# A change to a kernel

A Trainium2 kernel in raw Bass. Each change is traced through the code before it is run; then its result is given, and at the end why.

## The inputs

From the reference program:

~~~python
D_MODEL = 1024
BATCH = 1
SEQ = 512
DEPTH = 2
DEC_BATCH = 8
DEC_SEQ = 16
PAST_LEN = 256
CHUNK = 64
Q_BLOCK = 128
D_PLE = 256
N_HEADS_A = 8
QK_NOPE = 64
QK_ROPE = 32
V_HEAD = 64
KV_LORA = 128
Q_LORA = 256
WIDTH_A = N_HEADS_A * V_HEAD
CONV_CH = D_MODEL // 2
CONV_W = 31
CONV_STATE = CONV_W - 1
D_MIX = WIDTH_A + CONV_CH
D_IN = Q_LORA + KV_LORA + QK_ROPE + WIDTH_A + 2 * CONV_CH + CONV_CH
ROPE_THETA = 10000.0
ATTN_SCALE = (QK_NOPE + QK_ROPE) ** -0.5
EPS = 1e-6
NEG_INF = -1e30
kernel_name = "hymba_mla_conformer_stream_step"
_drawn_inputs = setup_inputs
def setup_inputs(seed: int = 0) -> dict:
    key = jax.random.key(seed)
    ks = jax.random.split(key, 24)
    f32 = jnp.float32
    def nrm(k, shape, scale=1.0):
        return jax.random.normal(k, shape, f32) * scale
    def gain(k, shape):
        return 1.0 + 0.05 * jax.random.normal(k, shape, f32)
    return {
        'x_prompt': nrm(ks[0], (BATCH, SEQ, D_MODEL)),
        'x_sample': nrm(ks[1], (DEC_BATCH, DEC_SEQ, D_MODEL)),
        'cache_ckv': nrm(ks[2], (DEPTH, DEC_BATCH, PAST_LEN, KV_LORA)),
        'cache_krope': nrm(ks[3], (DEPTH, DEC_BATCH, PAST_LEN, QK_ROPE)),
        'state_conv': nrm(ks[4], (DEPTH, DEC_BATCH, CONV_STATE, CONV_CH), 0.5),
        'p_prompt': nrm(ks[5], (DEPTH, BATCH, SEQ, D_PLE)),
        'p_sample': nrm(ks[6], (DEPTH, DEC_BATCH, DEC_SEQ, D_PLE)),
        'ln_in': gain(ks[7], (DEPTH, D_MODEL)),
        'w_in': nrm(ks[8], (DEPTH, D_MODEL, D_IN), D_MODEL ** -0.5),
        'ln_q': gain(ks[9], (DEPTH, Q_LORA)),
        'w_q_b': nrm(ks[10], (DEPTH, Q_LORA, N_HEADS_A * (QK_NOPE + QK_ROPE)), Q_LORA ** -0.5),
        'ln_kv': gain(ks[11], (DEPTH, KV_LORA)),
        'w_kv_b': nrm(ks[12], (DEPTH, KV_LORA, N_HEADS_A * (QK_NOPE + V_HEAD)), KV_LORA ** -0.5),
        'conv_w': nrm(ks[13], (DEPTH, CONV_W, CONV_CH), CONV_W ** -0.5),
        'conv_b': nrm(ks[14], (DEPTH, CONV_CH), 0.01),
        'ln_conv_g': gain(ks[15], (DEPTH, CONV_CH)),
        'ln_conv_b': nrm(ks[16], (DEPTH, CONV_CH), 0.01),
        'ln_out_a': gain(ks[17], (DEPTH, WIDTH_A)),
        'ln_out_c': gain(ks[18], (DEPTH, CONV_CH)),
        'w_out': nrm(ks[19], (DEPTH, D_MIX, D_MODEL), D_MIX ** -0.5),
        'w_pe': nrm(ks[20], (DEPTH, D_PLE, D_MODEL), D_PLE ** -0.5),
        'ln_pg': gain(ks[21], (DEPTH, D_MODEL)),
        'w_pg': nrm(ks[22], (DEPTH, D_MODEL, D_MODEL), D_MODEL ** -0.5),
        'ln_f': gain(ks[23], (D_MODEL,)),
    }
def setup_inputs(seed=0):
    import zlib
    import numpy as np
    out = dict(_drawn_inputs(seed))
    spreads = {}
    factors = {'conv_b': 3.813, 'ln_conv_b': 7.398, 'ln_pg': 5.656}
    for name, (base, spread) in spreads.items():
        noise = np.random.default_rng([zlib.crc32(name.encode()), seed]).standard_normal(out[name].shape)
        drawn = base * np.exp(spread * noise) if base else spread * noise
        out[name] = __import__('jax').numpy.asarray(drawn.astype(out[name].dtype))
    for name, factor in factors.items():
        out[name] = (out[name] * factor).astype(out[name].dtype)
    return out
~~~

## The kernel

This version passes the check below. Parts that the changes do not touch are left out, as marked.

~~~python
from contextlib import ExitStack
import concourse.bass as bass
from concourse import mybir
ALU = mybir.AluOpType
ACT = mybir.ActivationFunctionType
F32 = mybir.dt.float32
F32R = mybir.dt.float32r
I32 = mybir.dt.int32
BF16 = mybir.dt.bfloat16
P = 128
D = 1024
SEQ = 512
DEPTH = 2
NB, NS, PAST = 8, 16, 256
PLE = 256
HEADS, NOPE, ROPE, VH = 8, 64, 32, 64
# ... lines 17 to 24 left out
TOK = TILES * P
KT = D // P
RAW = 3
SPLIT = 2
CACHED = 4
NZ = QLORA + LORA + ROPE
# ... lines 31 to 45 left out
for _n, _m in [*enumerate([4, 4, 4, 4, 4, 4, 3, 3]), ("prep", 4), *((NB + u, (1, 1, 2, 2)[u % 4]) for u in range(UNITS))]:
# ... lines 47 to 52 left out
TAP_AT = {x: i for i, x in enumerate(TAP_ORDER)}
_left = list(TAP_ORDER)
def _take(n):
# ... lines 56 to 66 stand in the diff
CONV_OUT = {UNITS - 8: (0, 1), UNITS - 7: (2, 3), UNITS - 6: (4,)}
SAMPLE_HEADS = UNITS - 8
V_EARLY = 2
def shared_bank_plan():
    order = {"S": [], "T": [], "O": []}
    turn = [0]
    def cyc(*names):
        for n in names:
            order["STO"[turn[0] % 3]].append(n)
            turn[0] += 1
    cyc((0, "gain"))
    for step in FIRST:
        if step[0] == "x":
            cyc((0, step))
    for l in range(DEPTH):
# ... lines 82 to 93 stand in the diff
                order["O"].append((l, ("u", 2, s)))
            order["O"].append((l, ("o", s)))
            if s < NB - 2:
                order["T"].append((l, ("c", s + 2)))
# ... lines 98 to 102 left out
        for u in range(UNITS):
# ... lines 104 to 106 left out
            if u == 3:
                order["S"].append((l, ("v", 3)))
            if u in (4, 12, 20):
                order["S"].append((l, ("k", h + 1)))
            if u == SAMPLE_HEADS + 1:
# ... lines 112 to 118 stand in the diff
            for t in range(TILES):
                cyc((l, ("y", t, g)))
# ... lines 121 to 128 left out
def build(nc, a):
    ctx = ExitStack()
    plan = shared_bank_plan()
    with ctx:
        def sb(name, shape, dt=F32):
            return ctx.enter_context(nc.sbuf_tensor(name, shape, dt))
        H = sb("H", [P, TILES, D])
        Y = H
        XHI = sb("XHI", [P, TILES, KT, P], F32R)
        XLO = sb("XLO", [P, TILES, KT, P], F32R)
# ... lines 139 to 141 left out
        OTOK = sb("OTOK", [P, TILES, 512])
        PTR = sb("PTR", [P, 2, TOK])
        UX = sb("UX", [P, 2, BLOCKS_16, STATE + NS])
        UXf = UX[:, :, :, :].rearrange("p a n j -> p (a n j)")
# ... lines 146 to 152 stand in the diff
        CKVT = sb("CKVT", [P, SEQ])
        V = sb("V", [P, 4, 512])
        QL = V[:, 0:2, :].rearrange("p a (s h t) -> p (a s) h t", h=HEADS, t=NS)
        OL = sb("OL", [P, HEADS, P])
# ... lines 157 to 168 stand in the diff
        GT = sb("GT", [P, DEPTH, 30])
        CWT = sb("CWT", [P, 4, TAPS])
# ... lines 171 to 177 stand in the diff
        JUNK = sb("JUNK", [P, D], BF16)
        MS = sb("MS", [P, 32])
        RS = sb("RS", [P, 32])
        HR = sb("HR", [P, 8])
        NR = sb("NR", [P, 3, 16])
# ... lines 183 to 188 stand in the diff
        SSUM = sb("SSUM", [P, HEADS])
        BN6 = sb("BN6", [P, TILES, 6])
        MV = sb("MV", [P, TILES, 2])
        LNF = KH[:, 0:2, :].rearrange("p a b -> p (a b)")
# ... lines 193 to 195 left out
        def sem(name):
            return ctx.enter_context(nc.semaphore(name))
        ident_in = sem("ident_in")
        tables_in = sem("tables_in")
# ... lines 200 to 214 left out
        spilled = sem("spilled")
# ... lines 216 to 221 stand in the diff
        rstd_ready = sem("rstd_ready")
# ... lines 223 to 239 left out
        const_set = sem("const_set")
# ... lines 241 to 246 stand in the diff
        y_stored = sem("y_stored")
        ROWS_IN, SQUARES, RSTDS, GATES, EXPS, H_DONE = 96, 30, 6, 35, NB + UNITS, 2 * TILES
        CONVS, U_STORED, LATENTS_STORED = len(TAP_ORDER), 16 * (1 + NB), 64
        def bank(name):
            return shared[plan[name][0]]
        def fill_wait(eng, name):
            b, i = plan[name]
            if i:
                eng.wait_ge(drained[b], i)
        def fill_inc(ins, name):
            ins.then_inc(filled[plan[name][0]], 1)
        def filled_wait(eng, name):
            b, i = plan[name]
            eng.wait_ge(filled[b], i + 1)
        def drain_inc(ins, name):
            ins.then_inc(drained[plan[name][0]], 1)
        def copied_wait(eng, name):
            b, i = plan[name]
            eng.wait_ge(drained[b], i + 1)
# ... lines 266 to 272 left out
        def rsqrt(eng, chain, src, dst, n, parts=(0, 1)):
            half = NR[:, 0, 0:n]
# ... lines 275 to 287 left out
        AT_LAST = {PART[DEPTH - 1, "pg1", c]: c for c in range(4)}
        def split_place(i, low, k, n):
            if AT_LAST.get(i) == 2:
                return (XHI, XLO)[low][:, 2 * k:2 * k + 2, 0:2, :].rearrange("p t r e -> p t (r e)")
            slot = 0 if AT_LAST.get(i) == 3 else i % SPLIT
# ... lines 293 to 295 left out
        def part_used(eng, i):
            l, name, c = PARTS[i]
            if c == parts_of(name) - 1:
                eng.wait_ge(acc_filled[TILES - 1], BLK[l, name] + 1)
            else:
                eng.wait_ge(piece_used, sum(x[2] != parts_of(x[1]) - 1 for x in PARTS[:i + 1]))
# ... lines 302 to 310 left out
        def raw_slot(i):
# ... lines 312 to 317 stand in the diff
        def transfers(j):
            return 2 if CHUNKS[j][1][0] == "u" else 1
        def raw_wait(eng, j):
            eng.wait_ge(w_loaded[j % RAW], 16 * sum(transfers(x) for x in range(j % RAW, j + 1, RAW)))
        def load_piece(sp, j):
# ... lines 323 to 328 left out
            if name[0] == "u":
                src = a[w][l, 2 * P * c:2 * P * (c + 1), NZ + 512:NZ + 1536]
                src = src.rearrange("(k p) (g n) -> p k g n", p=P, g=2)[:, :, :, col - NZ - 512:col - NZ - 256]
                for k in range(2):
                    sp.dma_start(WR[:, j % RAW, k, :].rearrange("p (g n) -> p g n", g=2), src[:, k]).then_inc(signal, 16)
                return
            c += first_rows(name)
            src = a[w][l, 2 * P * c:2 * P * (c + 1), col:col + n]
            sp.dma_start(WR[:, j % RAW, :, 0:n], src.rearrange("(k p) n -> p k n", p=P)).then_inc(signal, 16)
        def load_rows(eng, l):
            for name, g, n in (("ln_in", G_IN, 8), ("ln_pg", G_PG, 8), ("ln_out_a", G_OUT, 4),
                               ("ln_out_c", G_OUT + 4, 4), ("ln_q", G_Q, 2), ("conv_b", G_CB, 4)):
                eng.dma_start(ROWS[g:g + n, :], a[name][l].rearrange("(k p) -> k p", p=P)).then_inc(rows_in, 16)
        def load_taps(eng, l):
            eng.dma_start(VT[0:TAPS, 1024:1536], a["conv_w"][l]).then_inc(taps_in, 16)
# ... lines 344 to 346 left out
        def load_wkv(eng, l):
            for x in range(2):
                src = a["w_kv_b"][l].rearrange("r (h x e) -> r x h e", x=2, h=HEADS)[:, x]
# ... lines 350 to 357 stand in the diff
            slot = s % CACHED
# ... lines 359 to 367 stand in the diff
            def piece(j):
                if j >= RAW:
                    pl, name, c = before = CHUNKS[j - RAW]
                    if before in PART:
                        sp.wait_ge(split_ready, PART[before] + 1)
                    else:
                        sp.wait_ge(acc_filled[TILES - 1], BLK[pl, name] + 1)
                load_piece(sp, j)
            if l == 0:
                sp.dma_start(IDENT[:, :], a["c_ident"]).then_inc(ident_in, 16)
                for t in range(TILES):
                    sp.dma_start(H[:, t, :], x_rows(t)).then_inc(x_in[t], 16)
# ... lines 380 to 388 left out
            if l:
                for t in range(TILES):
                    sp.wait_ge(h_done, H_DONE * (l - 1) + TILES + t + 1)
                    sp.dma_start(spill[:, t, :], H[:, t, :]).then_inc(spilled, 16)
            sp.dma_start(OTOK[:, 0:4, 0:PLE], a["p_prompt"][l, 0].rearrange("(t p) d -> p t d", p=P)).then_inc(p_in, 16)
# ... lines 394 to 400 stand in the diff
            ya_turned, yc_turned = CHUNK[l, "oa1", 1], CHUNK[l, "oc1", 1]
            for j in range(first_j + RAW + 2, ya_turned):
                piece(j)
            if l:
                sp.wait_ge(spilled, 16 * TILES)
            def residual(half, t):
                cols = slice(512 * half, 512 * (half + 1))
                filled_wait(sp, (l, ("y", t, half)))
                sp.wait_ge(squares, SQUARES * l + 15 + TILES * half + t + 1)
                sp.dma_start(H[:, t, cols], spill[:, t, cols] if l else x_rows(t)[:, cols]).then_inc(h_in[half][t], 16)
# ... lines 411 to 427 left out
        def sync_end(sp):
            for t in range(TILES):
                for half in range(2):
                    sp.wait_ge(y_ready[half], t + 1)
                dst = a["y_prompt"][0, P * t:P * (t + 1), :] if t < 4 else a["y_sample"].rearrange("b s d -> (b s) d")
                sp.dma_start(dst, H[:, t, :]).then_inc(y_stored, 16)
            sp.wait_ge(y_stored, 16 * TILES)
        def tensor_layer(pe, l):
            mm = nc.tensor.matmul
            def flip(out, in_):
                rows = in_.shape[0]
                return nc.tensor.transpose(out, in_, IDENT[0:rows, 0:rows])
            def quad(name):
                return bank((l, name))[:, :].rearrange("p (j t) -> p j t", t=P)
            def turn_rows(to):
                fill_wait(pe, (to, "gain"))
                pe.wait_ge(rows_in, ROWS_IN * (to + 1))
                fill_inc(flip(bank((to, "gain"))[:, 0:30], ROWS[:, :]), (to, "gain"))
            def flip_half(name, src):
                _, (_, _, g) = name
                fill_wait(pe, name)
# ... lines 449 to 452 left out
            def turn_small():
                fill_wait(pe, (l, "taps"))
                pe.wait_ge(taps_in, 16 * (l + 1))
                for c in range(4):
# ... lines 457 to 468 stand in the diff
                    fill_wait(pe, (l, name))
                    for c in range(4):
                        last = flip(bank((l, name))[:, 120 * c:120 * (c + 1)], VT[0:120, 512 * g + P * c:512 * g + P * (c + 1)])
                    fill_inc(last, (l, name))
            def turn_embeddings():
                pe.wait_ge(p_in, 32 * (l + 1))
                for g in range(3):
                    name = f"p{g}"
                    fill_wait(pe, (l, name))
# ... lines 478 to 481 left out
            def quantum(name, c, t, ks=(0, 1)):
# ... lines 483 to 489 left out
                for k in ks:
                    row = 2 * (c + first_rows(name)) + k
                    hi, lo = XHI[:, t, row, :], XLO[:, t, row, :]
# ... lines 493 to 548 left out
            def turn_latents(t):
                name = ("small", t)
                fill_wait(pe, (l, name))
# ... lines 552 to 555 left out
                fill_inc(flip(quad(name)[:, 3, :], Z[:, t, NZ + ROPE - P:NZ + ROPE]), (l, name))
            def sample_queries(g):
                name = f"qs{g}"
# ... lines 559 to 565 stand in the diff
                name = f"ql{g}"
                fill_wait(pe, (l, name))
                copied_wait(pe, (l, f"qs{g}"))
# ... lines 569 to 577 left out
            for t in range(TILES):
                if t < TILES - 1:
# ... lines 580 to 588 stand in the diff
                    copied_wait(pe, (l, ("small", TILES - 1)))
# ... lines 590 to 594 left out
            def embed(half, t, ks=(0, 1)):
# ... lines 596 to 598 left out
                if 0 in ks:
                    pe.wait_ge(acc_drained[t], BLK[l, f"pe{half}"])
# ... lines 601 to 611 left out
            def flip_cache(s):
                name = ("c", s)
                fill_wait(pe, (l, name))
                slot = s % CACHED
# ... lines 616 to 623 stand in the diff
                for j in range(w // P):
                    last = flip(quad(name)[:, j, :], SB[:, n % 2, P * j:P * (j + 1)])
                fill_inc(last, (l, name))
            def sample_values(s):
                name = ("o", s)
                fill_wait(pe, (l, name))
                copied_wait(pe, (l, ("p", s)))
# ... lines 631 to 635 left out
            def sample_scores(s):
                name = ("s", s)
                fill_wait(pe, (l, name))
                copied_wait(pe, (l, ("c", s)))
# ... lines 640 to 644 left out
            def keys(h):
                name = ("k", h)
                fill_wait(pe, (l, name))
                w = WKV[:, 0, h:h + 2, :].rearrange("p h e -> p (h e)")
                fill_inc(mm(bank((l, name))[:, :], w, CKVT[:, 0:SEQ], start=True, stop=True), (l, name))
            def queries(h):
# ... lines 651 to 657 stand in the diff
                name = ("s", NB + u)
# ... lines 659 to 665 stand in the diff
                fill_inc(mm(bank((l, name))[:, 0:w], QH[:, h % 2, P * i:P * (i + 1)], KH[:, h % 3, 0:w],
                            start=True, stop=True), (l, name))
            def values(u):
                h, i = divmod(u, 4)
                n = NB + u
                name = ("oh", h)
                if i == 0:
                    fill_wait(pe, (l, name))
                if h == 0:
                    copied_wait(pe, (l, ("v", i)))
                copied_wait(pe, (l, ("p", n)))
# ... lines 677 to 681 left out
            def value_rows(j):
                name = ("v", j)
                fill_wait(pe, (l, name))
                fill_inc(mm(bank((l, name))[:, :], CKVT[:, P * j:P * (j + 1)], WKV[:, 1, :, :], start=True, stop=True), (l, name))
            def sample_heads():
                fill_wait(pe, (l, "oa"))
                copied_wait(pe, (l, ("o", NB - 1)))
                for h in range(HEADS):
# ... lines 690 to 697 stand in the diff
                    latent_queries(0)
# ... lines 699 to 704 stand in the diff
            filler(0, slice(0, 1))
# ... lines 706 to 734 left out
            for u in range(UNITS):
                h, i = divmod(u, 4)
                if u < UNITS - 1:
                    scores(u + 1)
# ... lines 739 to 745 stand in the diff
                if i == 3 and h in (0, 2, 4):
                    keys(h + 2)
                filler(NB + u, slice(1, None))
# ... lines 749 to 752 left out
                if 0 <= u - EMBED < TILES:
                    if u == EMBED:
                        copied_wait(pe, (l, "p2"))
# ... lines 756 to 815 left out
        def scalar_layer(act, l, th, n_sq):
# ... lines 817 to 825 left out
            def copy(out, in_, scale=None):
                return av(out, in_, ACT.Copy) if scale is None else av(out, in_, ACT.Copy, scale=scale)
            def quad(name):
                return bank((l, name))[:, :].rearrange("p (j t) -> p j t", t=P)
# ... lines 830 to 841 left out
            def high_half(name):
                _, (_, t, g) = name
                filled_wait(act, name)
                src = bank(name)[:, :].rearrange("p (j t) -> p j t", t=P)
                copy(XHI[:, t, 4 * g:4 * g + 4, :], src).then_inc(half_hi, 1)
            if l == 0:
                copied_wait(act, (0, "gain"))
# ... lines 849 to 858 left out
            for t in range(TILES):
# ... lines 860 to 862 left out
                    act.wait_ge(h_done, H_DONE * (l - 1) + TILES + t + 1)
# ... lines 864 to 873 stand in the diff
                blocks = slice(BLOCKS_16 - NB + 4 * g, BLOCKS_16 - NB + 4 * g + 4)
                for c in range(2):
                    copy(UX[:, c, blocks, 0:STATE],
                         bank((l, name))[:, 120 * c:120 * (c + 1)].rearrange("p (b j) -> p b j", b=4))
                drain_inc(copy(VTv[:, 2 + g, 2:4, 0:120],
                               bank((l, name))[:, 240:480].rearrange("p (c x) -> p c x", c=2)), (l, name))
            high(first_i + 3)
            for g in range(3):
                name = f"p{g}"
                filled_wait(act, (l, name))
                m = min(2, TILES - 2 * g)
                for k in range(2):
# ... lines 886 to 894 stand in the diff
                if k >= 2:
# ... lines 896 to 913 left out
            def turned_u_out(c, parts=(0, 1)):
# ... lines 915 to 918 left out
                for part in parts:
# ... lines 920 to 925 left out
                    if part == 0:
                        src = bank((l, name))[:, :].rearrange("p (n j) -> p n j", j=NS)
# ... lines 928 to 989 left out
            def probs(n, w):
                copied_wait(act, (l, ("s", n)))
                av(SB[:, n % 2, 0:w], SB[:, n % 2, 0:w], ACT.Exp, scale=-1.0, bias=NBIAS[:, n:n + 1],
                   accum_out=SUMS[:, n:n + 1]).then_inc(exped, 1)
            def probs_out(n, k):
                name = ("p", n)
                filled_wait(act, (l, name))
                drain_inc(copy(PT[:, n % 2, 0:k, :], quad(name)[:, 0:k, :]), (l, name))
# ... lines 998 to 1004 stand in the diff
                drain_inc(copy(OL[:, :, NS * s:NS * (s + 1)],
                               bank((l, name))[:, 0:P].rearrange("p (h t) -> p h t", h=HEADS)), (l, name))
            def keys_out(h):
                name = ("k", h)
# ... lines 1009 to 1014 stand in the diff
                drain_inc(copy(V[:, j, :], bank((l, name))[:, :]), (l, name))
# ... lines 1016 to 1045 left out
            for u in range(UNITS):
                h, i = divmod(u, 4)
                for t in CONV_OUT.get(u, ()):
                    act.wait_ge(acc_filled[t], BLK[l, "cv"] + 1)
                    copy(VT[:, 512 * t:512 * (t + 1)], acc[t][:, :]).then_inc(acc_drained[t], 1)
# ... lines 1051 to 1055 left out
                    embedding_out(0, u - EMBED)
                if u < UNITS - 1:
# ... lines 1058 to 1063 stand in the diff
                probs_out(NB + u, i + 1)
                if u >= UNITS - V_EARLY:
# ... lines 1066 to 1135 left out
        def vector_layer(dve, l, chain, halves, k_th):
            tt, stt = nc.vector.tensor_tensor, nc.vector.scalar_tensor_tensor
            last = l == DEPTH - 1
            first_i = PART[l, "u0", 0]
            def quad(name):
                return bank((l, name))[:, :].rearrange("p (j t) -> p j t", t=P)
# ... lines 1142 to 1153 left out
            def low_half(name):
# ... lines 1155 to 1157 left out
                src = bank(name)[:, :].rearrange("p (j t) -> p j t", t=P)
# ... lines 1159 to 1174 left out
            drain_inc(nc.vector.tensor_copy(CWT[:, :, :], bank((l, "taps"))[:, 0:4 * TAPS].rearrange("p (c k) -> p c k", c=4)), (l, "taps"))
# ... lines 1176 to 1195 left out
            def taps(place):
                for c, k in place if isinstance(place, list) else TAP[place]:
                    w = CWT[:, c, k:k + 1]
                    out = VTv[:, :, c, :].rearrange("p t (b j) -> p t b j", j=NS)
                    src = UX[:, c % 2, :, k:k + NS].rearrange("p (t b) j -> p t b j", t=TILES)
                    if k == 0:
                        copied_wait(dve, (l, ("u", c, 0)))
                        copied_wait(dve, (l, ("u", c, 1)))
                        bias = GT[:, l, G_CB + c:G_CB + c + 1]
                        ins = nc.vector.tensor_scalar(out, src, w, bias, ALU.mult, ALU.add)
                    else:
                        dve.wait_ge(conv_done, CONVS * l + TAP_AT[c, k - 1] + 1)
                        ins = stt(out=out, in0=src, scalar=w, in1=out, op0=ALU.mult, op1=ALU.add)
# ... lines 1209 to 1215 stand in the diff
            low(first_i + 7)
            taps("z7")
            low(first_i + 8)
            taps("z8")
            low(first_i + 9)
            taps("z9")
            dve.wait_ge(squares, SQUARES * l + 15)
            rsqrt(dve, chain, MS[:, 5:15], RS[:, 5:15], 10).then_inc(rstd_ready, 1)
# ... lines 1224 to 1230 stand in the diff
            kr = Z[:, :, NZ - ROPE:NZ].rearrange("p t (a e) -> p t a e", a=2)
            tt(KRA[:, :, :, :], kr, ROPEK[:, :, 0:2, :], ALU.mult)
            tt(KRB[:, :, 0, :], kr[:, :, 1, :], ROPEK[:, :, 2, :], ALU.mult)
# ... lines 1234 to 1236 left out
            tt(kr, KRA[:, :, :, :], KRB[:, :, :, :], ALU.add).then_inc(latents_ready, 1)
            low(first_i + 10)
            taps("l10")
            low(first_i + 11)
            taps("l11")
            for g in range(2):
# ... lines 1243 to 1255 stand in the diff
                filled_wait(dve, (l, name))
                drain_inc(nc.vector.tensor_tensor_reduce(SB[:, n % 2, 0:w], bank((l, name))[:, 0:w], add, -SCALE, 3e38,
# ... lines 1258 to 1266 left out
            def sample_mask(s):
                name = ("s", s)
                filled_wait(dve, (l, name))
                first = 112 - NS * s
                drain_inc(nc.vector.tensor_tensor_reduce(
                    SB[:, s % 2, 0:PAST + P].rearrange("p (j k) -> p j k", k=P),
                    bank((l, name))[:, 0:PAST + P].rearrange("p (j k) -> p j k", k=P),
                    SMASK[:, :, first:first + P], -SCALE, 3e38, ALU.add, ALU.min, NBIAS[:, s:s + 1]), (l, name))
# ... lines 1275 to 1281 stand in the diff
                    sample_mask(s + 1)
                    taps(s)
# ... lines 1284 to 1288 left out
            def head_out(h):
# ... lines 1290 to 1293 left out
                filled_wait(dve, (l, name))
                own = quad(name)[:, :, VH * (h % 2):VH * (h % 2 + 1)]
                drain_inc(tt(OTOK[:, 0:4, VH * h:VH * (h + 1)], own,
# ... lines 1297 to 1323 left out
            for u in range(UNITS):
# ... lines 1325 to 1328 left out
                taps(TAP.get(NB + u, [])[:1])
                if u == SAMPLE_HEADS:
# ... lines 1331 to 1338 stand in the diff
                    filler_gate("prep")
# ... lines 1340 to 1348 left out
            copied_wait(dve, (l, ("oh", HEADS - 1)))
            copied_wait(dve, (l, "oa"))
# ... lines 1351 to 1371 left out
            def norm_of_y(group):
                at = slice(15 + TILES * group, 20 + TILES * group)
# ... lines 1374 to 1376 left out
            def onto_residual(name, t):
                half, group = int(name[2]), int(name[1] == "c")
# ... lines 1379 to 1459 left out
            def scaled(t):
                dve.wait_ge(rstd_ready, RSTDS * DEPTH + t + 1)
                hh = H[:, t, 512:1024]
                stt(out=hh, in0=hh, scalar=RS[:, t:t + 1], in1=LNF[:, 512:1024], op0=ALU.mult,
                    op1=ALU.mult).then_inc(y_ready[1], 1)
# ... lines 1465 to 1473 left out
                scaled(TILES - 1)
# ... lines 1475 to 1497 stand in the diff
                pool.dma_start(a[name + "_sample"][l].rearrange("b s r -> (b s) r"),
# ... lines 1499 to 1518 stand in the diff
        def pool_end(pool):
# ... lines 1520 to 1558 left out
def constants():
    import numpy as np
    f = np.float32
    half = ROPE // 2
# ... lines 1563 to 1592 left out
~~~

## The check

Each version is built for the chip and then run in the instruction-level simulator with its race detector on. The run must end, and the outputs must be finite and agree with the reference within bounds. A version can fail by a data race, a semaphore race, a deadlock, NaN or inf, wrong values, a read of memory that it has not written, or a refusal by the build. The simulator fills memory that was never written with NaN and refuses most reads of bytes that still belong to an earlier tile.

## Change 1, to the kernel above

~~~diff
--- before.py
+++ after.py
@@ -56,11 +56,11 @@
     out = _left[:n]
     del _left[:n]
     return out
-TAP = {place: _take(n) for place, n in zip(("z5", "z6", "z7", "z8", "z9", "l10", "l11", "q0", "q1", "g13"), (1, 4, 5, 5, 5, 6, 6, 2, 2, 8))}
+TAP = {place: _take(n) for place, n in zip(("z5", "z6", "z7", "z8", "z9", "l10", "l11", "q0", "q1", "g13"), (1, 4, 5, 5, 5, 6, 6, 2, 2, 5))}
 for _n in range(NB):
     TAP[_n] = _take((4, 4, 5, 4, 5, 4, 4, 4)[_n])
 TAP["turn"] = _take(2)
-for _u, _m in enumerate((1, 3, 3, 2, 0, 2, 3, 2, 1, 2, 3, 1, 1, 3, 3, 2, 1, 2, 0, 2, 2, 2, 1, 2)):
+for _u, _m in enumerate((1, 3, 3, 2, 0, 2, 3, 2, 1, 2, 3, 1, 1, 3, 3, 2, 2, 2, 1, 2, 2, 2, 2, 2)):
     TAP[NB + _u] = _take(_m)
 assert not _left
 EMBED = UNITS - 5
@@ -82,12 +82,14 @@
         if l:
             for t in range(TILES):
                 cyc((l, ("x", t, 1)))
-        cyc(*((l, n) for n in ("taps", "uk0", "uk1", "st0", "st1", "p0", "p1", "p2")))
+        cyc(*((l, n) for n in ("taps", "uk", "st0", "st1", "p0", "p1", "p2")))
         cyc(*((l, ("u", c, part)) for c in range(2) for part in range(2)))
         for t in range(TILES):
             cyc((l, ("small", t)))
         cyc(*((l, n) for n in ("qs0", "qs1", "ql0", "ql1")))
         order["T"] += [(l, ("c", 0)), (l, ("c", 1))]
+        order["S"].append((l, ("qr", 0)))
+        order["O"].append((l, ("qr", 1)))
         for s in range(NB):
             order["S"].append((l, ("s", s)))
             if s in (0, 1):
@@ -112,7 +114,7 @@
                 order["S"].append((l, "oa"))
             if i == 0:
                 order["O"].append((l, ("oh", h)))
-            if i == 2 and h < HEADS - 1:
+            if i == 2 and h in (1, 3, 5):
                 order["T"].append((l, ("q", h + 1)))
             order["T"].append((l, ("p", NB + u)))
         for g in range(2):
@@ -146,7 +148,8 @@
         VT = sb("VT", [P, 4 * TOK])
         VTv = VT[:, :].rearrange("p (t c e) -> p t c e", c=4, e=P)
         EMB = [[UXf[:, x:x + 512] for x in (64, 576, 1088, 1904, 2416)], []]
-        WQ = sb("WQ", [P, 2, HEADS, 128])
+        WQ = sb("WQ", [P, 2, HEADS // 2, 256])
+        WQR = sb("WQR", [P, 2, 2, HEADS // 2, 2, 16])
         WKV = sb("WKV", [P, 2, HEADS, 64])
         Z = sb("Z", [P, TILES, NZ + ROPE])
         CQT = sb("CQT", [P, 2, TOK])
@@ -157,12 +160,12 @@
         UKT = OL
         EMB[1] += [OTOK[:, t, :] for t in range(TILES)]
         KH = sb("KH", [P, 3, 512])
-        QH = sb("QH", [P, 2, 512])
-        QS = QH[:, :, :].rearrange("p a (s h t) -> p (a s) h t", h=HEADS, t=NS)
+        QH = sb("QH", [P, 3, 512])
+        QS = QH[:, 1:3, :].rearrange("p a (s h t) -> p (a s) h t", h=HEADS, t=NS)
         SB = sb("SB", [P, 2, 512])
         PT = sb("PT", [P, 2, 4, P])
         CKV = V[:, 2:4, :].rearrange("p a (b j r) -> p (a b) j r", b=2, r=LORA)
-        CKR = sb("CKR", [P, CACHED, 2, 128])
+        CKR = sb("CKR", [P, CACHED, P])
         CTK = sb("CTK", [P, 2, PAST + P])
         TH = sb("TH", [P, 2, 512])
         ROWS = VT[0:30, 1536:1536 + P]
@@ -171,7 +174,7 @@
         LNKV = sb("LNKV", [P, LORA])
         LCG, LCB = (OL[:, 4 * g:4 * g + 4, :].rearrange("p h t -> p (h t)") for g in range(2))
         IDENT = sb("IDENT", [P, P])
-        ROPET = sb("ROPET", [P, TOK])
+        ROPET = sb("ROPET", [P, 2, TOK - SEQ])
         ROPEK = sb("ROPEK", [P, TILES, 4, 16])
         MASK = sb("MASK", [P, 512], BF16)
         SMASK = sb("SMASK", [P, 3, 240], BF16)
@@ -183,6 +186,8 @@
         RSV = sb("RSV", [P, TILES])
         KRA = SB[:, 0, 0:32 * TILES].rearrange("p (t a e) -> p t a e", t=TILES, a=2)
         KRB = SB[:, 1, 0:32 * TILES].rearrange("p (t a e) -> p t a e", t=TILES, a=2)
+        COS8, SIN8 = SB[:, 0, :], SB[:, 1, :]
+        QROT = [OTOK[:, x, :] for x in range(4)]
         NBIAS = sb("NBIAS", [P, NB + UNITS])
         SUMS = sb("SUMS", [P, NB + UNITS])
         RSUM = sb("RSUM", [P, NB + UNITS])
@@ -216,6 +221,7 @@
         h_in = [[sem(f"h_in{half}{t}") for t in range(TILES)] for half in range(2)]
         p_in = sem("p_in")
         wq_rot = sem("wq_rot")
+        wqr_ready = sem("wqr_ready")
         lnconv_in = sem("lnconv_in")
         cache_in = [sem(f"cache_in{i}") for i in range(CACHED)]
         squares = sem("squares")
@@ -241,6 +247,10 @@
         wq_in = sem("wq_in")
         lnkv_in = sem("lnkv_in")
         rope_copied = sem("rope_copied")
+        rope8_in = sem("rope8_in")
+        q_rotated = sem("q_rotated")
+        q_spilled = sem("q_spilled")
+        q_rot_in = [sem(f"q_rot_in{slot}") for slot in range(3)]
         lnf_in = sem("lnf_in")
         lnf_applied = sem("lnf_applied")
         y_ready = [sem(f"y_ready{half}") for half in range(2)]
@@ -312,6 +322,7 @@
             j = CHUNK[PARTS[i]]
             return j, WR[:, j % RAW, :, 0:width(PARTS[i][1])]
         spill = nc.dram_tensor("residual_spill", (P, TILES, D), F32, kind="Internal").ap()
+        q_spill = nc.dram_tensor("queries_spill", (HEADS, 4, NS, SEQ), F32, kind="Internal").ap()
         sums_spill = nc.dram_tensor("sums_spill", (P, NB), F32, kind="Internal").ap()
         def x_rows(t):
             return a["x_prompt"][0, P * t:P * (t + 1), :] if t < 4 else a["x_sample"].rearrange("b s d -> (b s) d")
@@ -350,8 +361,10 @@
                 eng.dma_start(WKV[:, x, :, :], src).then_inc(wkv_in, 16)
         def load_wq(eng, l):
             for k in range(2):
-                eng.dma_start(WQ[:, k, :, 0:NOPE + ROPE],
-                              a["w_q_b"][l, P * k:P * (k + 1), :].rearrange("p (h e) -> p h e", h=HEADS)).then_inc(wq_in, 16)
+                src = a["w_q_b"][l, P * k:P * (k + 1), :].rearrange("p (g x e) -> p x g e", g=HEADS // 2, x=2)
+                eng.dma_start(WQ[:, k, :, 128:224], src[:, 1]).then_inc(wq_in, 16)
+                eng.dma_start(WQ[:, k, :, 64:128], src[:, 0, :, 0:NOPE]).then_inc(wq_in, 16)
+                eng.dma_start(WQ[:, k, :, 0:ROPE], src[:, 0, :, NOPE:]).then_inc(wq_in, 16)
         def load_lnkv(eng, l):
             eng.dma_start(LNKV[:, :], a["ln_kv"][l].unsqueeze(0).to_broadcast([P, LORA])).then_inc(lnkv_in, 16)
         def load_cache(pool, l, s):
@@ -359,9 +372,9 @@
             src = a["cache_ckv"][l, s]
             pool.dma_start(CKV[:, slot, :, :], src.rearrange("(j p) r -> p j r", p=P)).then_inc(cache_in[slot], 16)
             src = a["cache_krope"][l, s].rearrange("(j p) r -> p j r", p=P)
+            dst = CKR[:, slot, :].rearrange("p (j k r) -> p k j r", j=2, k=2)
             for k in range(2):
-                lo = NOPE + ROPE * k
-                pool.dma_start(CKR[:, slot, :, lo:lo + ROPE], src).then_inc(cache_in[slot], 16)
+                pool.dma_start(dst[:, k], src).then_inc(cache_in[slot], 16)
         def sync_layer(sp, l):
             last = l == DEPTH - 1
             first_j = CHUNK[l, "u0", 0]
@@ -394,7 +407,8 @@
             sp.dma_start(OTOK[:, 4, 0:PLE], a["p_sample"][l].rearrange("b s d -> (b s) d")).then_inc(p_in, 16)
             piece(first_j + RAW + 1)
             if l == 0:
-                sp.dma_start(ROPET[:, :], a["c_ropet"]).then_inc(tables_in, 16)
+                sp.dma_start(ROPET[:, 0, :], a["c_ropet"][:, SEQ:TOK]).then_inc(tables_in, 16)
+                sp.dma_start(ROPET[0:NOPE, 1, :], a["c_ropet"][NOPE:P, SEQ:TOK]).then_inc(tables_in, 16)
                 sp.dma_start(ROPEK[:, :, :, :], a["c_ropek"]).then_inc(tables_in, 16)
             load_wq(sp, l)
             load_lnkv(sp, l)
@@ -457,12 +471,10 @@
                     last = flip(bank((l, "taps"))[:, TAPS * c:TAPS * (c + 1)], VT[0:TAPS, 1024 + P * c:1024 + P * (c + 1)])
                 fill_inc(last, (l, "taps"))
                 pe.wait_ge(wkv_in, 32 * (l + 1))
-                for g in range(2):
-                    name = f"uk{g}"
-                    fill_wait(pe, (l, name))
-                    for j in range(4):
-                        last = flip(quad(name)[0:NOPE, j, :], WKV[:, 0, 4 * g + j, :])
-                    fill_inc(last, (l, name))
+                fill_wait(pe, (l, "uk"))
+                for j in range(4):
+                    last = flip(quad("uk")[:, j, :], WKV[:, 0, 2 * j:2 * j + 2, :].rearrange("p h e -> p (h e)"))
+                fill_inc(last, (l, "uk"))
                 pe.wait_ge(state_in, 16 * (l + 1))
                 for g in range(2):
                     name = f"st{g}"
@@ -559,7 +571,8 @@
                 fill_wait(pe, (l, name))
                 for j in range(4):
                     for k in range(2):
-                        last = mm(quad(name)[:, j, :], WQ[:, k, 4 * g + j, :], CQT[:, k, SEQ:TOK],
+                        w = WQ[:, k, 2 * g + j // 2, P * (j % 2):P * (j % 2 + 1)]
+                        last = mm(quad(name)[:, j, :], w, CQT[:, k, SEQ:TOK],
                                   start=(k == 0), stop=(k == 1))
                 fill_inc(last, (l, name))
             def latent_queries(g):
@@ -580,9 +593,8 @@
                     turn_latents(t + 1)
                 quantum("u1", 2, t)
             pe.wait_ge(wq_rot, 2 * (l + 1))
-            pe.wait_ge(wq_in, 32 * (l + 1))
-            copied_wait(pe, (l, "uk0"))
-            copied_wait(pe, (l, "uk1"))
+            pe.wait_ge(wq_in, 96 * (l + 1))
+            copied_wait(pe, (l, "uk"))
             for t in range(TILES):
                 quantum("u1", 3, t)
                 if t == 0:
@@ -616,8 +628,7 @@
                 pe.wait_ge(cache_in[slot], 48 * (s // CACHED + 1 + l * NB // CACHED))
                 for j in range(2):
                     flip(quad(name)[:, j, :], CKV[:, slot, j, :])
-                    last = flip(quad(name)[:, 2 + j, :], CKR[:, slot, j, :])
-                fill_inc(last, (l, name))
+                fill_inc(flip(quad(name)[:, 2, :], CKR[:, slot, :]), (l, name))
             def flip_probs(n, w):
                 name = ("p", n)
                 fill_wait(pe, (l, name))
@@ -651,7 +662,16 @@
                 name = ("q", h)
                 fill_wait(pe, (l, name))
                 for k in range(2):
-                    last = mm(bank((l, name))[:, :], WQ[:, k, h, :], CQT[:, k, 0:SEQ], start=(k == 0), stop=(k == 1))
+                    last = mm(bank((l, name))[:, :], WQ[:, k, h // 2, 64:192], CQT[:, k, 0:SEQ],
+                              start=(k == 0), stop=(k == 1))
+                fill_inc(last, (l, name))
+            def rotated_queries(half):
+                name = ("qr", half)
+                fill_wait(pe, (l, name))
+                pe.wait_ge(wqr_ready, 4 * (l + 1))
+                for k in range(2):
+                    w = WQR[:, k, half].rearrange("p g x e -> p (g x e)")
+                    last = mm(bank((l, name))[:, :], w, CQT[:, k, 0:SEQ], start=(k == 0), stop=(k == 1))
                 fill_inc(last, (l, name))
             def scores(u):
                 h, i = divmod(u, 4)
@@ -659,7 +679,8 @@
                 fill_wait(pe, (l, name))
                 if i == 0:
                     copied_wait(pe, (l, ("k", h - h % 2)))
-                    copied_wait(pe, (l, ("q", h)))
+                    copied_wait(pe, (l, ("q", h - h % 2)))
+                    pe.wait_ge(q_rot_in[h % 3], 16 * (h // 3 + 1 + (3, 3, 2)[h % 3] * l))
                 if u == 8:
                     pe.wait_ge(rope_copied, 16 * (l + 1))
                 w = P * (i + 1)
@@ -690,8 +711,8 @@
                     last = mm(bank((l, "oa"))[:, VH * h:VH * (h + 1)], OL[:, h, :], WKV[:, 1, h, :], start=True, stop=True)
                 fill_inc(last, (l, "oa"))
             if l == 0:
-                pe.wait_ge(tables_in, 16 * 2)
-                pe.wait_ge(const_set, 10)
+                pe.wait_ge(tables_in, 16 * 3)
+                pe.wait_ge(const_set, 9)
             for t in range(TILES):
                 quantum("ga", 0, t)
                 if t == 1:
@@ -699,6 +720,9 @@
                     latent_queries(1)
                 if t == 2:
                     flip_cache(0)
+                    rotated_queries(0)
+                if t == 3:
+                    rotated_queries(1)
             copied_wait(pe, (l, "ql1"))
             sample_scores(0)
             flip_cache(1)
@@ -739,7 +763,7 @@
                 filler(NB + u, slice(0, 1))
                 for t in CONV_OUT.get(u, ())[:1]:
                     turn_conv(t)
-                if i == 2 and h < HEADS - 1:
+                if i == 2 and h in (1, 3, 5):
                     queries(h + 1)
                 if u == 2:
                     value_rows(3)
@@ -864,10 +888,11 @@
                 mean_square(H[:, t, :], t, D)
                 if t == 1:
                     high(first_i + 2)
-            for g in range(2):
-                name = f"uk{g}"
-                filled_wait(act, (l, name))
-                drain_inc(copy(UKT[0:NOPE, 4 * g:4 * g + 4, :], quad(name)[0:NOPE, :, :]), (l, name))
+            filled_wait(act, (l, "uk"))
+            for a in range(2):
+                out = copy(UKT[0:NOPE, :, :].rearrange("p (g a) r -> p a g r", a=2)[:, a],
+                           quad("uk")[NOPE * a:NOPE * (a + 1), :, :])
+            drain_inc(out, (l, "uk"))
             for g in range(2):
                 name = f"st{g}"
                 filled_wait(act, (l, name))
@@ -886,9 +911,10 @@
                     src = bank((l, name))[:, 0:2 * P * m].rearrange("p (t k e) -> p k t e", k=2, e=P)[:, k]
                     out = copy(PTR[:, k, 2 * P * g:2 * P * g + P * m].rearrange("p (t e) -> p t e", e=P), src)
                 drain_inc(out, (l, name))
-            act.wait_ge(wq_in, 32 * (l + 1))
-            copy(WQ[:, :, :, 96:112], WQ[:, :, :, 80:96]).then_inc(wq_rot, 1)
-            copy(WQ[:, :, :, 112:128], WQ[:, :, :, 64:80]).then_inc(wq_rot, 1)
+            act.wait_ge(wq_in, 96 * (l + 1))
+            rot = WQ[:, :, :, :].rearrange("p k g (x c) -> p (k g) x c", c=64)[:, :, 0::3, :]
+            copy(rot[:, :, :, 32:48], rot[:, :, :, 16:32]).then_inc(wq_rot, 1)
+            copy(rot[:, :, :, 48:64], rot[:, :, :, 0:16]).then_inc(wq_rot, 1)
             def tanh_acc(t, hr):
                 k = th[0]
                 th[0] += 1
@@ -998,7 +1024,10 @@
             def cache_out(s):
                 name = ("c", s)
                 filled_wait(act, (l, name))
-                drain_inc(copy(CTK[:, :, 0:PAST], bank((l, name))[:, :].rearrange("p (a k) -> p a k", a=2)), (l, name))
+                copy(CTK[:, 0, 0:PAST], bank((l, name))[:, 0:PAST])
+                for j in range(2):
+                    out = copy(CTK[NOPE:P, 1, P * j:P * (j + 1)], quad(name)[NOPE * j:NOPE * (j + 1), 2, :])
+                drain_inc(out, (l, name))
             def sample_out(s):
                 name = ("o", s)
                 filled_wait(act, (l, name))
@@ -1009,6 +1038,11 @@
                 filled_wait(act, (l, name))
                 copy(KH[0:NOPE, h % 3, :], bank((l, name))[0:NOPE, :])
                 drain_inc(copy(KH[0:NOPE, (h + 1) % 3, :], bank((l, name))[NOPE:P, :]), (l, name))
+            def queries_out(h):
+                name = ("q", h)
+                filled_wait(act, (l, name))
+                copy(QH[0:NOPE, h % 3, :], bank((l, name))[0:NOPE, :])
+                drain_inc(copy(QH[0:NOPE, (h + 1) % 3, :], bank((l, name))[NOPE:P, :]), (l, name))
             def value_rows_out(j):
                 name = ("v", j)
                 filled_wait(act, (l, name))
@@ -1058,6 +1092,8 @@
                     probs(NB + u + 1, P * ((i + 1) % 4 + 1))
                 if u == 2:
                     value_rows_out(3)
+                if i == 2 and h in (1, 3, 5):
+                    queries_out(h + 1)
                 if i == 3 and h in (0, 2, 4):
                     keys_out(h + 2)
                     filler_out(NB + u)
@@ -1209,7 +1245,7 @@
                     ins.then_inc(conv_done, 1)
             gated_u(0)
             if l == 0:
-                dve.wait_ge(const_set, 10)
+                dve.wait_ge(const_set, 9)
             taps("z5")
             low(first_i + 6)
             taps("z6")
@@ -1224,7 +1260,7 @@
             dve.wait_ge(rstd_ready, RSTDS * l + 2)
             dve.wait_ge(lnkv_in, 16 * (l + 1))
             if l == 0:
-                dve.wait_ge(tables_in, 16 * 2)
+                dve.wait_ge(tables_in, 16 * 3)
             for t in range(TILES):
                 lat = Z[:, t, QLORA:QLORA + LORA]
                 stt(out=lat, in0=lat, scalar=RS[:, 10 + t:11 + t], in1=LNKV[:, :], op0=ALU.mult, op1=ALU.mult)
@@ -1243,13 +1279,24 @@
                 taps(f"q{g}")
                 name = f"qs{g}"
                 filled_wait(dve, (l, name))
-                rope = ROPET[:, SEQ:TOK].rearrange("p (s t) -> p s t", t=NS)
-                for j in range(4):
-                    out = tt(QS[:, :, 4 * g + j, :], quad(name)[:, j, :].rearrange("p (s t) -> p s t", t=NS),
-                             rope, ALU.mult)
-                drain_inc(out, (l, name))
+                heads = QS.rearrange("p s (g x) t -> p x g s t", x=2)
+                rope = ROPET.rearrange("p a (s t) -> p a s t", t=NS).unsqueeze(2).to_broadcast([P, 2, 2, NB, NS])
+                new = bank((l, name))[:, :].rearrange("p (g x s t) -> p x g s t", x=2, s=NB, t=NS)
+                at = slice(2 * g, 2 * g + 2)
+                nc.vector.tensor_copy(heads[0:NOPE, 0, at], new[NOPE:P, 0])
+                tt(heads[NOPE:P, 0, at], new[0:NOPE, 0], rope[0:NOPE, 1], ALU.mult)
+                drain_inc(tt(heads[:, 1, at], new[:, 1], rope[:, 0], ALU.mult), (l, name))
             low(first_i + 12)
             gated_u(1)
+            dve.wait_ge(rope8_in, 32 * (l + 1))
+            filled_wait(dve, (l, ("qr", 0)))
+            x = bank((l, ("qr", 0)))[:, :]
+            tt(QROT[0], x, COS8, ALU.mult).then_inc(q_rotated, 1)
+            drain_inc(tt(QROT[3], x, SIN8, ALU.mult), (l, ("qr", 0)))
+            filled_wait(dve, (l, ("qr", 1)))
+            x = bank((l, ("qr", 1)))[:, :]
+            tt(QROT[1], x, COS8, ALU.mult).then_inc(q_rotated, 1)
+            drain_inc(stt(out=QROT[2], in0=x, scalar=-1.0, in1=SIN8, op0=ALU.mult, op1=ALU.mult), (l, ("qr", 1)))
             taps("g13")
             def mask(n, w, add):
                 name = ("s", n)
@@ -1275,7 +1322,9 @@
             def queries_out(h):
                 name = ("q", h)
                 filled_wait(dve, (l, name))
-                drain_inc(tt(QH[:, h % 2, :], bank((l, name))[:, :], ROPET[:, 0:SEQ], ALU.mult), (l, name))
+                for a in range(2):
+                    out = nc.vector.tensor_copy(QH[0:NOPE, h + a, :], bank((l, name))[NOPE * a:NOPE * (a + 1), :])
+                drain_inc(out, (l, name))
             sample_mask(0)
             for s in range(NB):
                 if s < NB - 1:
@@ -1331,8 +1380,6 @@
                     sample_heads_out()
                 if i == 0 and h:
                     head_out(h - 1)
-                if i == 2 and h < HEADS - 1:
-                    queries_out(h + 1)
                 taps(TAP.get(NB + u, [])[1:])
                 filler_gate(NB + u)
                 if u == 0:
@@ -1475,23 +1522,32 @@
         def pool_start(pool):
             nc.gpsimd.memset(UX[:, :, 0, 0:STATE], 0.0).then_inc(const_set, 1)
             nc.gpsimd.memset(UX[:, :, 1, 0:STATE - NS], 0.0).then_inc(const_set, 1)
-            nc.gpsimd.memset(CKR[:, :, :, 0:NOPE], 0.0).then_inc(const_set, 1)
             nc.gpsimd.memset(SMASK[:, 0:2, :], 0.0).then_inc(const_set, 1)
             nc.gpsimd.memset(SMASK[:, 2, 0:112], NEG).then_inc(const_set, 1)
             nc.gpsimd.memset(SMASK[:, 2, 112:128], 0.0).then_inc(const_set, 1)
             nc.gpsimd.memset(SMASK[:, 2, 128:240], NEG).then_inc(const_set, 1)
-            nc.gpsimd.memset(CTK[0:NOPE, 1, PAST:], 0.0).then_inc(const_set, 1)
+            nc.gpsimd.memset(CTK[0:NOPE, 1, :], 0.0).then_inc(const_set, 1)
             nc.gpsimd.memset(MASK[:, :], 0.0).then_inc(const_set, 1)
-            pool.wait_ge(const_set, 9)
+            pool.wait_ge(const_set, 8)
             nc.gpsimd.memset(MASK[0:P // 2, 512 - P // 2:512], NEG).then_inc(const_set, 1)
         def pool_layer(pool, l):
+            def halves_of_rotated():
+                pool.wait_ge(wq_in, 96 * (l + 1))
+                rot = WQ[:, :, :, :].rearrange("p k g (x c) -> p k g x c", c=64)[:, :, :, 0::3, :]
+                for k in range(2):
+                    for half in range(2):
+                        nc.gpsimd.tensor_copy(WQR[:, k, half], rot[:, k, :, :, 16 * half:16 * (half + 1)]).then_inc(wqr_ready, 1)
             if l:
                 filled_wait(pool, (l - 1, ("oh", HEADS - 1)))
             for s in range(CACHED):
                 load_cache(pool, l, s)
             pool.dma_start(a["new_conv_sample"][l, :, 0:STATE - NS, :],
                            a["state_conv"][l, :, NS:STATE, :]).then_inc(states_stored, 16)
+            halves_of_rotated()
             pool.wait_ge(latents_ready, l + 1)
+            for x, row in ((COS8, NOPE), (SIN8, P - 16)):
+                src = a["c_ropet"][row:row + 16, 0:SEQ].unsqueeze(0).to_broadcast([HEADS, 16, SEQ])
+                pool.dma_start(x, src).then_inc(rope8_in, 16)
             for name, col, n in (("new_ckv", QLORA, LORA), ("new_krope", NZ - ROPE, ROPE)):
                 pool.dma_start(a[name + "_prompt"][l, 0].rearrange("(t p) r -> p t r", p=P),
                                Z[:, 0:4, col:col + n]).then_inc(latents_stored, 16)
@@ -1499,20 +1555,36 @@
                                Z[:, 4, col:col + n]).then_inc(latents_stored, 16)
             copied_wait(pool, (l, ("small", TILES - 2)))
             pool.dma_start(KH[NOPE:P, 2, :], KH[NOPE:P, 0, :]).then_inc(rope_copied, 16)
+            for x in range(2):
+                copied_wait(pool, (l, ("qr", x)))
+            pool.wait_ge(q_rotated, 2 * (l + 1))
+            for h in range(HEADS):
+                pool.dma_start(q_spill[h].rearrange("x j n -> j x n"), OTOK[NS * h:NS * (h + 1), 0:4, :]).then_inc(q_spilled, 16)
+            def rotated(h):
+                pool.dma_start(QH[NOPE:P, h % 3, :], q_spill[h].rearrange("x j n -> (x j) n")).then_inc(q_rot_in[h % 3], 16)
+            for s in range(CACHED, NB):
+                filled_wait(pool, (l, ("o", s - CACHED)))
+                load_cache(pool, l, s)
+                if s == CACHED:
+                    pool.wait_ge(q_spilled, 16 * HEADS * (l + 1))
+                    rotated(0)
+            filled_wait(pool, (l, ("s", NB - 1)))
+            rotated(1)
+            rotated(2)
             pool.wait_ge(gated, GATES * l + 2 * TILES)
             pool.dma_start(a["new_conv_prompt"][l, 0], Y[P - STATE:P, TILES - 2, 512:1024]).then_inc(u_stored, 16)
             for s in range(NB):
                 pool.dma_start(a["new_conv_sample"][l, s, STATE - NS:STATE, :],
                                Y[NS * s:NS * (s + 1), TILES - 1, 512:1024]).then_inc(u_stored, 16)
-            for s in range(CACHED, NB):
-                filled_wait(pool, (l, ("o", s - CACHED)))
-                load_cache(pool, l, s)
             pool.wait_ge(exped, EXPS * l + NB)
             pool.dma_start(sums_spill[:, :], SUMS[:, 0:NB]).then_inc(sums_out, 16)
             pool.wait_ge(sums_out, 16 * (l + 1))
             src = sums_spill.rearrange("(h t) s -> s t h", t=NS)
             for s in range(NB):
                 pool.dma_start(SSUM[NS * s:NS * (s + 1), :], src[s], allow_slow_non_contiguous=True).then_inc(sums_in, 16)
+            for h in range(3, HEADS):
+                filled_wait(pool, (l, ("s", NB + 4 * (h - 3) + 3)))
+                rotated(h)
             filled_wait(pool, (l, "oa"))
             pool.dma_start(LCG, a["ln_conv_g"][l].unsqueeze(0).to_broadcast([P, CH])).then_inc(lnconv_in, 16)
             pool.dma_start(LCB, a["ln_conv_b"][l].unsqueeze(0).to_broadcast([P, CH])).then_inc(lnconv_in, 16)
~~~

### Trace

1. The diff, in order.
- The TAP counts are redistributed.
- The plan replaces `uk0`/`uk1` by `uk`, adds `("qr", 0)` in S and `("qr", 1)` in O, and keeps q for even heads only.
- WQ changes layout and WQR is new. QH grows to 3 slots with QS on slots 1 and 2. CKR halves, ROPET shrinks, COS8/SIN8 alias SB and QROT aliases OTOK.
- New semaphores: `wqr_ready`, `rope8_in`, `q_rotated`, `q_spilled`, and three `q_rot_in`. New DRAM: `q_spill`.
- The loads of WQ, the cache and ROPET change, as do `wq_in` (96), `tables_in` (48) and `const_set` (9).
- TensorE paired `uk` flips, paired queries, `rotated_queries` and the scores waits change.
- ScalarE `uk`, rotation copies, `cache_out` and `queries_out` change.
- VectorE qs evacuation, QROT products and `queries_out` change.
- Pool memsets, WQR copies, the spill, the rotated loads and the order of cache loads change.

2. TAP. The old first list sums to 44 and the new one to 41. The unit list goes from 44 to 47: its first sixteen entries still give 32, and its last eight go from 12 to 15. With 34 and 2 the total is 41+34+2+47 = 124 = 4·31, so `assert not _left` holds.

3. WQ layout. Per pair, `src[:, 1]` fills columns 128:224 (odd nope 128:192, odd rope 192:224). The even nope goes to 64:128 and the even rope to 0:32. `rot` takes blocks 0 and 3 of 64 columns; c 32:48 receives 16:32 and 48:64 receives 0:16, so all 256 columns are written. Queries read 64:192, which is even nope then odd nope. Six DMAs of 16 make 96 per layer, matching every `wq_in` wait. Pool reads c 0:32 while ScalarE writes c 32:64: the bytes are disjoint.

4. Sample queries. For j=0 the weights are columns 0:128, so rows 0:64 of the result are rope+rot and 64:128 are nope; for j=1 the order is nope, then rope+rot. VectorE copies `new[NOPE:P, 0]` to rows 0:64 and multiplies `new[0:NOPE, 0]` by `rope[0:NOPE, 1]`, loaded from `c_ropet` rows 64:128. The odd heads use full-height slot 0. Rows 64:128 of ROPET slot 1 are never written; are they read? Only `[0:NOPE, 1]` is, so no. Each multiply has one SBUF input and one PSUM input and the copy has one PSUM input, so the Trainium skill's VectorE page's hazard of two SBUF inputs in different quadrants does not arise. Patterns have three free dims.

5. `uk`. The flip of heads 2j, 2j+1 puts head 2j+a at rows 64a. ScalarE copies rows 64a to UKT heads g·2+a. One fill, one drain, one `copied_wait`. The loop variable `a` becomes local to `scalar_layer`; would a direct `a[...]` there break? The printed lines of that function contain none, and the load helpers have their own scope.

6. Cache. CKR column j·64+k·32+r flips to that row, so rows 64j..64j+63 hold the duplicated rope keys of block j, and they go to `CTK[NOPE:P, 1, 128j:]`. CTK rows 0:64 of half 1, columns 0:PAST, formerly came from flipped zeros; now `memset(CTK[0:NOPE, 1, :])` writes them. There are eight memsets, then `wait_ge(const_set, 8)`, then a ninth: PE waits for 9 before `sample_scores(0)`. Cache increments stay 3·16 = 48.

7. Rotated products. WQR[:, k, half] is ordered (g x e), so output partition is 16·head+e. COS8 repeats 16 rows over eight heads, consistent with that. QROT rows 0..3 are x1·cos, x2·cos, −x2·sin, x1·sin, matching the old row order 64:80, 80:96, 96:112, 112:128, with SIN8 from `c_ropet` row 112. The destination `SB[:, 0, :]` is [128,512] against a [8,16,512] source; element counts and order agree. No printed line shows the builder refusing that.

8. Aliases in time. Does COS8 overwrite KRA? The DMA waits `latents_ready` l+1, incremented by the add that last reads KRA and KRB. Next, `sample_mask(0)` rewrites SB after the QROT reads: `taps("g13")` stands between them on VectorE, and from its second tap on it waits on `conv_done` of a tap issued after those reads. Does QROT overwrite the embeddings in OTOK? VectorE first waits on `("qr", 0)` filled, and PE issues that matmul after `turn_embeddings`; the Trainium skill's TensorE page states that matmuls complete in program order. Does `head_out(0)` overwrite OTOK before the spill reads it? Its values follow scores that waited `q_rot_in[0]`, and `rotated(0)` is issued only after `q_spilled` 128·(l+1). Closed.

9. Spill. Pool waits for both qr drains and `q_rotated` 2(l+1), covering all four products. Eight DMAs give 128. Layer 1 rewrites `q_spill` after the wait on `("oh", 7)` of layer 0, which follows scores that consumed every rotated load.

10. `q_rot_in`. Slot 0 takes heads 0, 3, 6, slot 1 takes 1, 4, 7 and slot 2 takes 2, 5: (3,3,2) per layer. Head 0 waits for 16, head 3 for 32, head 6 for 48; head 0 of layer 1 waits for 64. `rotated(3)` is issued after `("s", NB+3)` is filled, so head 0's wait has passed and its scores have ended. Head 7 waits unit 19, the last of head 4. No two loads on one semaphore overlap.

11. QH slots. `rotated(0)` touches slot 0, which QS does not use. `rotated(1)` and `rotated(2)` come after the scores of sample 7 are filled, the last read of QS. ScalarE `queries_out(2)` at u=6 writes slots 2 and 0, head 0 having ended at u=3. `queries_out(4)` at u=14 writes slots 1 and 2, heads 1 and 2 being done; `queries_out(6)` at u=22 writes 0 and 1, heads 3 and 4 being done. The first `queries_out(0)` writes slots 0 and 1, where slot 1 holds samples 0..3; its old slot 0 also held samples 0..3, so the needed order is the same. The call itself is in lines left out.

12. Deadlock. PE at `ga` t=2 fills T with c0 and S with qr0, at t=3 O with qr1, then `sample_scores(0)` in S. The plan puts qr0 before s0 and qr1 before `("u", 2, 0)`. VectorE drains qr after `gated_u(1)` and `rope8_in`, which needs only Pool work gated by `latents_ready`. That needs nothing later on VectorE. At u=6 ScalarE runs `queries_out` before `probs_out`, matching T's q, then p. Pool's conv stores now follow sample 7's scores. Does that phase wait on `u_stored`? The waits on it are in lines left out; the printed sample-phase lines contain none.

13. Space. WQ is unchanged at 8192 bytes, WQR +2048, QH +2048, CKR −2048, ROPET −1536: net +512 bytes per partition. The total cannot be formed.

14. No fault follows from the printed lines. The riskiest access is the rotated DMA into `QH[NOPE:P, h % 3, :]`, closed by `filled_wait(pool, (l, ("s", NB + 4 * (h - 3) + 3)))` and, for slots 1 and 2, by the wait on `("s", NB - 1)`. Remaining doubt lies in the shape of the COS8 transfer, the small growth and the unseen `u_stored` waits. The forecast is a pass.

Verdict before the run: it passes the check (chance of passing: 73 in 100).

### Result

The version failed with a data race.

~~~text
RaceCondition: Single-core race (core 0)
READ(QH) without proper synchronization with prior op WRITE(QH) that updates q_rot_in0 to 32, but this READ only waited on q_rot_in0 >= 16. The prior op is SDMA packets on SWDGE queue 0 (qPoolDynamic) engines 0,1,2,3,4,5,6,7,8,9,10,11,12,13,14,15 (#61 on engine 0).
Prior Instruction I-8363 :  PL DMACopy wait:S[filled_S]>=27 out=[dt.float32@QH_set+98304:[[1536, 64], [1, 512]]] in=[dt.float32@queries_spill_set+98304:[[512, 64], [1, 512]]] queue=qPoolDynamic mode=Copy oob_is_err=True cce_op=AluOpType.bypass single_packet=False ant_dge_precooked=False  update:S[q_rot_in0]+=16
Current Instruction I-1392 :  PE Matmult wait:S[rope_copied]>=16 out=[dt.float32@sharedS_set:[[512, 128], [1, 128]]] in=[dt.float32@KH_set+1024:[[1536, 128], [1, 128]], dt.float32@QH_set:[[1536, 128], [1, 128]]] start_tensor_calc=True stop_tensor_calc=True tile_size=(128, 128) tile_position=(0, 0)  update:S[filled_S]++1
~~~

## Trying a fix

The current instruction is a `Matmult` reading `KH` at 1024 (slot 2) and `QH` at 0 (slot 0), waiting on `rope_copied`. That is `scores(8)`, head 2. The prior write is the Pool load into `QH` from partition 64, slot 0: `rotated(3)`, which takes `q_rot_in0` to 32; the 16 is head 0's wait. Change 1 places, loads and waits by `h % 3`, but the unchanged matmul in `scores` still reads `QH[:, h % 2, ...]`. Head 2 therefore reads head 0's slot while `rotated(3)`, released once unit 3 is filled, may rewrite it. Heads 3, 4 and 5 also pick wrong slots; heads 0, 1, 6 and 7 agree by arithmetic. The read must use `h % 3`; a stronger wait would leave wrong queries. No other printed read of `QH` keeps the old index.

~~~diff
--- before.py
+++ after.py
@@ -685,5 +685,5 @@
                     pe.wait_ge(rope_copied, 16 * (l + 1))
                 w = P * (i + 1)
-                fill_inc(mm(bank((l, name))[:, 0:w], QH[:, h % 2, P * i:P * (i + 1)], KH[:, h % 3, 0:w],
+                fill_inc(mm(bank((l, name))[:, 0:w], QH[:, h % 3, P * i:P * (i + 1)], KH[:, h % 3, 0:w],
                             start=True, stop=True), (l, name))
             def values(u):
~~~

Each head now reads the slot that `queries_out` and `rotated` fill and that `q_rot_in[h % 3]` guards. `rotated(3)` follows head 0's last scores, and each later load follows the head three before it. ScalarE's writes at units 6, 14 and 22 also touch only finished slots. No count or space changes. What remains is a fault hidden behind the first one, such as a left-out wait on `u_stored` or something in layer 1, so a pass is likely. Chance of passing: 85 in 100.

The patched version passed the check.

The run confirms the one-line patch in the simulator, through both layers; the patched version was not run on a chip. It cures the fault: no wait is added, the program now reads other bytes for heads 2 to 5, and nothing of the change is given up. The feared second fault in the left-out waits on `u_stored` or in layer 1 did not show. No other printed place needs mending.

## Why change 1 failed

A rotating buffer's reader has to use its writers' slot function, because its data is in that slot and the waits are placed for readers that use it. `q_rot_in[h % 3]` and the wait on head h − 3's scores do not order the reads that heads 2 to 5 make of slot `h % 2` with the next load into that slot. In the passing kernel `QH` had two slots, and `queries_out` wrote by `h % 2`, as `scores` read.

A chip would be harmed (not run): by u = 8 ScalarE's `queries_out(2)` has put head 3's nope rows in slot 0, so head 2 would score with another head's queries even if the race were ordered.

The trace in hindsight. Steps 11 and 14 went wrong; step 10's counts of `q_rot_in` hold. Step 11 followed the writers of each QH slot and took the reader's slot to be `h % 3`: "head 0 having ended at u=3" was treated as the end of slot 0's use. It never quoted the consuming operand in `scores`, whose line stands in the printed kernel just below the lines of that hunk and does not appear in the diff.

Step 11's claim for `queries_out(4)` holds as an ordering: PE issues `scores(15)`, head 3's last read of slot 1, before `queries(4)`, whose fill that evacuation awaits. But `rotated(4)`, `rotated(6)` and `rotated(7)` are not ordered with the reads by heads 3, 4 and 5 in the wrong slots of the failing version (no run reported these).

Step 14 picked the very DMA in the message, but closed it with `filled_wait(pool, (l, ("s", NB + 4 * (h - 3) + 3)))`, which marks the end of head h − 3's scores and not of every reader of that slot. With the index mended in the patched version, the same wait suffices.

To carry over. When a change alters the slot count of a rotating buffer, find every unchanged line that indexes it, and evaluate writer and reader indices for the first head where the old and new moduli differ.
